# A change to a kernel

A Trainium2 kernel in raw Bass. Each change is traced through the code before it is run; then its result is given, and at the end why.

## The inputs

From the reference program:

~~~python
D_MODEL = 1024
BATCH = 1
SEQ = 256
DEPTH = 1
DEC_BATCH = 8
DEC_SEQ = 1
PAST_LEN = 2048
PAGE_SIZE = 128
HEAD_DIM = 64
ATT_HEADS = 8
ATT_W = ATT_HEADS * HEAD_DIM
MEM_HEADS = 4
MEM_W = MEM_HEADS * HEAD_DIM
CONV_W = D_MODEL // 4
MIX_W = ATT_W + CONV_W + MEM_W
PROJ_W = 3 * ATT_W + MEM_W + 3 * CONV_W
N_MEM = 256
CONV_K = 3
MOBA_BLOCK = 256
MOBA_TOPK = 3
Q_BLOCK = 128
N_EXPERTS = 32
TOP_K = 4
D_FF = D_MODEL
SWIGLU_LIMIT = 7.0
SWIGLU_ALPHA = 1.702
EXPERT_BLOCK = 128
LN_EPS = 1e-5
DN_ALPHA = (2 * DEPTH) ** 0.25
DN_BETA = (8 * DEPTH) ** -0.25
kernel_name = 'moba_shortconv_memxattn_moe_step'
~~~

The reference program's inputs, by name, type and shape:

~~~text
x_prompt: float32 [1, 256, 1024]
x_sample: float32 [8, 1, 1024]
cache_k: float32 [1, 160, 128, 8, 64]
cache_v: float32 [1, 160, 128, 8, 64]
cache_mem_k: float32 [1, 8, 256, 4, 64]
cache_mem_v: float32 [1, 8, 256, 4, 64]
state_conv: float32 [1, 8, 2, 256]
page_table: int32 [8, 16]
mem_prompt: float32 [1, 256, 1024]
w_in: float32 [1, 1024, 2560]
w_mem_kv: float32 [1, 1024, 512]
w_conv: float32 [1, 3, 256]
g_mix: float32 [1, 1024]
w_out: float32 [1, 1024, 1024]
ln1_g: float32 [1, 1024]
ln1_b: float32 [1, 1024]
w_router: float32 [1, 1024, 32]
b_router: float32 [1, 32]
w_gate_up: float32 [1, 32, 1024, 2048]
b_gate_up: float32 [1, 32, 2048]
w_down: float32 [1, 32, 1024, 1024]
b_down: float32 [1, 32, 1024]
ln2_g: float32 [1, 1024]
ln2_b: float32 [1, 1024]
~~~

## The kernel

This version passes the check below. Parts that the changes do not touch are left out, as marked.

~~~python
from contextlib import ExitStack
import concourse.bass as bass
from concourse import mybir
ALU = mybir.AluOpType
ACT = mybir.ActivationFunctionType
AX = mybir.AxisListType
F32 = mybir.dt.float32
BF16 = mybir.dt.bfloat16
I32 = mybir.dt.int32
U32 = mybir.dt.uint32
BIG = 1.0e30
PARTS = 128
# ... lines 13 to 19 left out
def layer_kernel(nc, x_prompt, x_sample, cache_k, cache_v, cache_mem_k, cache_mem_v, state_conv, page_table,
# ... lines 21 to 41 left out
    E = w_router.shape[2]
    FF = w_down.shape[2]
# ... lines 44 to 53 left out
    STAGED = 3
# ... lines 55 to 65 left out
    with ctx:
# ... lines 67 to 73 left out
        RA = sb("pages_a", [PARTS, PAGES * AW])
# ... lines 75 to 86 left out
        block_table = sb("block_table", [1, ENTRIES + E + 3], I32)
# ... lines 88 to 147 left out
        staged = RA[:, 0:STAGED * 2 * FF].rearrange("p (k n) -> p k n", k=STAGED)
        assert STAGED * 2 * FF <= 6 * D
# ... lines 150 to 301 left out
        table_ready, parts_ready = sem("block_table"), sem("sample_parts")
# ... lines 303 to 322 left out
        stage_in, STAGE_IN = (w_q_in, w_k_in, w_v_in)[0:STAGED], 16
        dn_in = [sem(f"down_in{k}") for k in range(DK)]
        dve_n, pool_n = Counter(sem("dve_step")), Counter(sem("pool_step"))
# ... lines 326 to 339 left out
        def back_count(b):
            return BACK_ORDER.index(b) + 1
        def spans(mem):
            return ((0, NP), (NP, 2 * NP)) if mem else ((0, PARTS), (PARTS, PARTS + NP))
        K_HALF = [1, 1] + [b % 2 for b in range(2, NS)]
        def ring_total(b):
            return 16 * (K_HALF.count(b % 2) + b // 2 + 1)
        LOGIT_BANK = [bank[3], bank[5], bank[6], bank[7]]
        MEM_BANK = [bank[0], bank[1], bank[0], bank[1]]
        def keys_total(b):
            return 16 * K_HALF[:b + 1].count(K_HALF[b])
        def masked_count(b):
            return b + 1 + b // 4
        def columns_of(pe, quad):
            pe.wait_ge(om_ready, masked_count(4 * quad + 3) + 1)
            for j in range(4):
                at_col = 320 + j * NS + 4 * quad
                last = pe.matmul(bank[5][:, at_col:at_col + 4], o_masked[:, quad, j * PARTS:(j + 1) * PARTS], row_sel,
                                 start=True, stop=True)
            last.then_inc(oc_ready, 1)
        def ln_square(c):
            return gate_up_w[:, 0, 0:D]
        block = ctx.enter_context(nc.Block())
        @block.sync
        def _(sp):
            sp.dma_start(x_rows[:, 0:2, :], x_prompt[0].rearrange("(c p) d -> p c d", p=PARTS)).then_inc(x_in, 16)
            sp.dma_start(x_rows[0:NS, 2, :], x_sample[:, 0, :]).then_inc(x_in, 16)
            w_in_k = w_in[0].rearrange("(k p) n -> p k n", p=PARTS)
            sp.dma_start(w_in_a[:, :, 0:512], w_in_k[:, :, 0:512]).then_inc(w_q_in, 16)
            sp.dma_start(w_in_b, w_in_k[:, :, 2048:2560]).then_inc(w_ch_in, 16)
            sp.dma_start(mem_rows, mem_prompt[0].rearrange("(c p) d -> p c d", p=PARTS)).then_inc(mem_in, 16)
            sp.dma_start(w_mem, w_mem_kv[0].rearrange("(k p) n -> p k n", p=PARTS)).then_inc(w_mem_in, 16)
            sp.wait_ge(ring_in[1][1], 16)
            sp.dma_start(w_in_a[:, :, 512:1024], w_in_k[:, :, 512:1024]).then_inc(w_k_in, 16)
            sp.dma_start(w_in_a[:, :, 1024:1536], w_in_k[:, :, 1024:1536]).then_inc(w_v_in, 16)
            sp.dma_start(w_in_a[:, :, 1536:2048], w_in_k[:, :, 1536:2048]).then_inc(w_m_in, 16)
            sp.wait_ge(tile_ready, tile_no[("proj", CB + 1)] + 1)
            sp.wait_ge(ring_in[1][1], keys_total(NS - 1))
            sp.wait_ge(back_multiplied, 2 * 4)
            sp.dma_start(w_o, w_out[0].rearrange("(j p) n -> p j n", p=PARTS)).then_inc(w_out_in, 16)
            sp.wait_ge(back_multiplied, 2 * 5)
            sp.dma_start(ln1_gain, ln1_g[0][None, :].broadcast_to([PARTS, D])).then_inc(ln1_in, 16)
            sp.dma_start(ln1_bias, ln1_b[0][None, :].broadcast_to([PARTS, D])).then_inc(ln1_in, 16)
            def load_memory_keys(i):
                sp.dma_start(mem_k[i].rearrange("p b g c -> p b (g c)"),
                             cache_mem_k[0, 2 * i:2 * i + 2].rearrange("b (p g) h d -> p b (g h d)", p=PARTS)).then_inc(mem_kv_in, 16)
            sp.wait_ge(pv_ready, NU)
            sp.wait_ge(rows_stored, 16 * 6)
            for i in range(4):
                load_memory_keys(i)
            sp.wait_ge(conv_turned, 1)
            sp.dma_start(mem_v.rearrange("p b g c -> p b (g c)"),
                         cache_mem_v[0].rearrange("b (p g) h d -> p b (g h d)", p=PARTS)).then_inc(w_mem_in, 16)
            sp.wait_ge(ptt_ready, 1)
            for r in range(3):
                sp.dma_start(bias_left[r * E:(r + 1) * E, 0:2 * FF], b_gate_up[0]).then_inc(bias_in, 16)
            gu_k = w_gate_up[0].rearrange("e (k p) n -> e p k n", p=PARTS)
            dn_k = w_down[0].rearrange("e (k p r) n -> e p k (r n)", p=PARTS, r=2)
            sp.wait_ge(unit_read, 2 * (NS - 1))
            for part in range(2):
                sp.wait_ge(ring_in[(NS - 1) % 2][part], ring_total(NS - 1))
            sp.dma_start(ln2_gain, ln2_g[0][None, :].broadcast_to([PARTS, D])).then_inc(ln2_in, 16)
            sp.dma_start(ln2_bias, ln2_b[0][None, :].broadcast_to([PARTS, D])).then_inc(ln2_in, 16)
            sp.wait_ge(pieces_ready, 3)
            def load_gate_up(*tiles_k):
                for k in tiles_k:
                    sp.dma_start(gate_up_w[:, k, :], gu_k[0, :, k, :]).then_inc(gu_in[k], 16)
            def load_down(*tiles_k):
                for k in tiles_k:
                    sp.dma_start(down_tiles[:, k, :], dn_k[0, :, k, :]).then_inc(dn_in[k], 16)
            sp.wait_ge(mpv_done, 1)
            load_down(*range(at_scores // (2 * D)))
            load_gate_up(3)
            sp.wait_ge(unit_read, 2 * NS)
            sp.wait_ge(pv_done, NS)
            load_down(*range(at_scores // (2 * D), DK))
            sp.wait_ge(oc_copied, 2)
            sp.wait_ge(conv_stored, 16 * 2)
            load_gate_up(2)
            sp.wait_ge(proj_ready, 3)
# ... lines 420 to 425 stand in the diff
                for k in range(first, KC):
                    sp.wait_ge(gu_used, last * KC + (k + 1))
                    sp.dma_start(gate_up_w[:, k, :],
                                 gu_k[bass.ds(e, 1), :, k, :].rearrange("a p n -> (a p) n")).then_inc(gu_in[k], 16)
                for k in range(DK):
# ... lines 431 to 437 stand in the diff
                    sp.dma_start(staged[:, k, :],
                                 gu_k[bass.ds(e, 1), :, k, :].rearrange("a p n -> (a p) n")).then_inc(stage_in[k], 16)
                load_expert(e, STAGED)
            last_no = sp.value_load(n_blocks[0:1, 1:2], min_val=E - 1, max_val=MAX_BLOCKS - 1)
            sp.wait_ge(gu_used, last_no * KC + 4)
            sp.dma_start(bias_down, b_down[0]).then_inc(down_bias_in, 16)
            for c in range(2):
                sp.wait_ge(y_ready, c + 1)
                sp.dma_start(y_prompt[0, c * PARTS:(c + 1) * PARTS, :], x_rows[:, c, :]).then_inc(out_done, 16)
            sp.wait_ge(y_ready, 3)
            sp.dma_start(y_sample[:, 0, :], x_rows[0:NS, 2, :]).then_inc(out_done, 16)
            sp.wait_ge(out_done, 16 * 4)
            sp.wait_ge(rows_stored, 16 * 6)
            sp.wait_ge(conv_stored, 16 * 2)
        @block.tensor
        def _(pe):
            def tile_wait(i):
                if i >= 4:
                    pe.wait_ge(tile_copied, i - 3)
            def copied(t):
                pe.wait_ge(tile_copied, tile_no[t] + 1)
            def spread(b):
                if b == 1:
                    pe.wait_ge(page_rows_ready, 1)
                if b >= 2:
                    pe.wait_ge(front_scored, b - 1)
                    pe.wait_ge(query_kept, b - 1)
                pe.matmul(bank[6 + b % 2][:, :], row_pick(b), q_new, start=True, stop=True).then_inc(qb_ready, 1)
            def row_pick(b):
                return ident[0:NS, b:b + 1].broadcast_to([NS, PARTS])
            pe.wait_ge(consts_made, IDENT_MADE)
            pe.wait_ge(consts_made, PAGE_HOT_MADE)
            pe.wait_ge(page_f_ready, 1)
            pe.matmul(bank[7][:, 0:NS], page_hot, page_nos, start=True, stop=True).then_inc(page_spread, 1)
            for i, (kind, n) in enumerate(tiles):
                out = bank[i % 4]
                tile_wait(i)
                if kind == "small":
                    if n == 0:
                        pe.wait_ge(smalls_in, 48)
                        last = pe.transpose(out[:, 0:KC], stage[0:KC, 0:PARTS], ident[0:KC, 0:KC])
                    elif n == 1:
                        for j in range(2):
                            last = pe.transpose(out[:, j * 3:j * 3 + 3], stage[0:3, 256 + j * 128:384 + j * 128], ident[0:3, 0:3])
                    else:
                        for j in range(2):
                            last = pe.transpose(out[:, j * 16:j * 16 + 16], stage[0:16, 512 + j * 128:640 + j * 128],
                                                ident[0:16, 0:16])
                elif kind == "xt":
                    pe.wait_ge(x_in, 32)
                    for c in range(3):
                        rows = PARTS if c < 2 else NS
                        last = pe.transpose(out[:, c * PARTS:c * PARTS + rows],
                                            x_rows[0:rows, c, n * PARTS:(n + 1) * PARTS], ident[0:rows, 0:rows])
                elif kind == "proj":
                    pe.wait_ge(w_q_in if n < CK else w_k_in if n < CV else w_v_in if n < CM else w_m_in if n < CC else w_ch_in, 16)
                    copied(("xt", KC - 1))
                    for k in range(KC):
                        w = w_in_a[:, k, n * PARTS:(n + 1) * PARTS] if n < 16 else \
                            w_in_b[:, k, (n - 16) * PARTS:(n - 15) * PARTS]
                        last = pe.matmul(out[:, 0:T], w, x_cols[:, k, :], start=(k == 0), stop=(k == KC - 1))
                elif kind == "mt":
                    pe.wait_ge(mem_in, 16)
                    for c in range(2):
                        last = pe.transpose(out[:, c * PARTS:(c + 1) * PARTS],
                                            mem_rows[:, c, n * PARTS:(n + 1) * PARTS], ident[:, :])
                elif kind == "mkv":
                    pe.wait_ge(w_mem_in, 16)
                    copied(("mt", KC - 1))
                    for k in range(KC):
                        last = pe.matmul(out[:, 0:NMEM], w_mem[:, k, n * PARTS:(n + 1) * PARTS], mem_x[:, k, :],
                                         start=(k == 0), stop=(k == KC - 1))
                elif kind in ("qs", "ks", "vs", "qms"):
                    first, chunks = {"qs": (CQ, 4), "ks": (CK, 4), "vs": (CV, 4), "qms": (CM, 2)}[kind]
                    copied(("proj", first + chunks - 1))
                    for j in range(chunks):
                        last = pe.transpose(out[0:NS, j * PARTS:(j + 1) * PARTS], p_cols[:, first + j, NP:T], ident[:, :])
                else:
                    copied(("mkv", 3))
                    for j in range(4):
# ... lines 518 to 855 left out
            pe.wait_ge(table_ready, 1)
# ... lines 857 to 889 left out
            with pe.Fori(0, MAX_BLOCKS // 4) as group:
# ... lines 891 to 928 left out
        def _(act):
# ... lines 930 to 1107 left out
            act.wait_ge(table_ready, 1)
# ... lines 1109 to 1131 left out
            with act.Fori(0, MAX_BLOCKS // 4) as group:
# ... lines 1133 to 1146 left out
        def _(pool):
# ... lines 1148 to 1199 left out
                elif b < 2:
                    pool.wait_ge(back_scored, back_count(NS - 2 + b))
                else:
                    pool.wait_ge(unit_read, 2 * (b - 2) + part + 1)
                load_part(rows_v, b, b % 2, part)
            def multiply_back(b, q):
                pool.wait_ge(ring_in[K_HALF[b]][1], keys_total(b))
                pool.wait_ge(query_kept, b + 1)
                pages = ring[K_HALF[b]][:, q * 4 * AW:(q + 1) * 4 * AW].rearrange("p (g n) -> p g n", g=4)
                pool.tensor_tensor(pages, pages, q_wide[b % 4].unsqueeze(1).broadcast_to([PARTS, 4, AW]), ALU.mult)\
                    .then_inc(back_multiplied, 1)
            pool.wait_ge(page_rows_ready, 1)
            load_keys(0, 0)
            load_keys(0, 1)
            multiply_back(0, 2)
            multiply_back(0, 3)
            load_keys(1, 0)
            pool.wait_ge(tile_copied, tile_no[("proj", CQ + 3)] + 1)
            for h in range(HEADS):
                last = pool.tensor_scalar(head_slope_eye[:, h, :], ident, -2.0 ** (-8.0 * (h + 1) / HEADS), None, ALU.mult)
            last.then_inc(consts_made, 1)
            load_keys(1, 1)
            load_keys(2, 0)
            multiply_back(1, 2)
            load_keys(3, 0)
            multiply_back(1, 3)
            load_keys(2, 1)
            load_keys(4, 0)
            load_keys(3, 1)
            multiply_back(2, 2)
            multiply_back(2, 3)
            load_keys(5, 0)
            multiply_back(3, 2)
            multiply_back(3, 3)
            load_keys(6, 0)
            load_keys(4, 1)
            load_keys(5, 1)
            multiply_back(4, 2)
            multiply_back(4, 3)
            load_keys(7, 0)
            multiply_back(5, 2)
            multiply_back(5, 3)
            load_keys(6, 1)
            load_values(0, 0)
            load_keys(7, 1)
            multiply_back(6, 2)
            multiply_back(6, 3)
            load_values(1, 0)
            pool.wait_ge(tile_copied, len(tiles))
            iota(logits, [[1, PAGES], [PAGES, PARTS]], base=-PAST).then_inc(consts_made, 1)
            u = p_cols[:, CC:CC + 2, :]
            step(pool.tensor_tensor(u, u, p_cols[:, CH:CH + 2, :], ALU.mult))
            for j in range(2):
                o = o_cols[:, OCONV + j, 0:NP]
                t = p_cols[:, CH + j, 0:NP]
                step(pool.tensor_scalar(o, u[:, j, 0:NP], w_cols[:, j, 2:3], None, ALU.mult))
                for back in (1, 2):
                    step(pool.tensor_scalar(t[:, 0:NP - back], u[:, j, 0:NP - back], w_cols[:, j, 2 - back:3 - back], None,
                                            ALU.mult))
                    step(pool.tensor_tensor(o[:, back:NP], o[:, back:NP], t[:, 0:NP - back], ALU.add))
                step(pool.tensor_tensor(o, o, p_cols[:, CB + j, 0:NP], ALU.mult))
                so_, ts = o_cols[:, OCONV + j, NP:T], c_s[:, j, :]
                step(pool.tensor_scalar(so_, u[:, j, NP:T], w_cols[:, j, 2:3], None, ALU.mult))
                for back in (1, 2):
                    step(pool.tensor_scalar(ts, s_cols[:, j, :, 2 - back], w_cols[:, j, 2 - back:3 - back], None, ALU.mult))
                    step(pool.tensor_tensor(so_, so_, ts, ALU.add))
                step(pool.tensor_tensor(so_, so_, p_cols[:, CB + j, NP:T], ALU.mult))
                if j == 0:
                    load_values(1, 1)
            pool.sem_inc(conv_done, 1)
            load_values(0, 1)
            def load_router():
                pool.wait_ge(mem_scored, 2)
                pool.dma_start(w_r, w_router[0].rearrange("(p k) e -> p k e", p=PARTS)).then_inc(router_in, 16)
                pool.dma_start(br_row, b_router[0][None, :].broadcast_to([PARTS, E])).then_inc(router_in, 16)
            for b in range(2, NS):
                if b == 3:
                    load_router()
                for part in range(2):
                    load_values(b, part)
# ... lines 1280 to 1286 stand in the diff
                left = x_left[0:rows]
                for piece in range(3):
                    whole = x_rows[0:rows, c, :] if piece == 0 else left
                    split = x_pieces[c][piece][0:rows]
                    step(pool.tensor_copy(split, whole))
                    if piece < 2:
                        step(pool.tensor_tensor(left, whole, split, ALU.subtract))
            for piece in (1, 2):
                step(pool.tensor_copy(sample_packed[32 * piece:32 * piece + NS, :], x_pieces[2][piece][0:NS]))
# ... lines 1296 to 1305 stand in the diff
        def _(dve):
            def step(instruction):
                dve.wait_ge(dve_n.sem, dve_n.on(instruction))
            dve.wait_ge(consts_made, ROWI_MADE)
            step(dve.tensor_scalar(rowi[:, 1:2], rowi[:, 0:1], HEADS - 1, None, ALU.bitwise_and))
            step(dve.tensor_scalar(rowi[:, 2:3], rowi[:, 0:1], 3, 3, ALU.logical_shift_right, ALU.bitwise_and))
            step(dve.tensor_scalar(rowi[:, 3:4], rowi[:, 0:1], 5, None, ALU.logical_shift_right))
            step(dve.tensor_scalar(rowi[:, 4:5], rowi[:, 0:1], 3, None, ALU.bitwise_and))
            step(dve.tensor_scalar(rowi[:, 5:6], rowi[:, 0:1], 2, 7, ALU.logical_shift_right, ALU.bitwise_and))
            step(dve.tensor_scalar(rowi[:, 6:7], rowi[:, 0:1], 3, None, ALU.logical_shift_right))
            step(dve.tensor_scalar(rowi[:, 7:8], rowi[:, 0:1], 31, None, ALU.bitwise_and))
            step(dve.tensor_scalar(rowi[:, 8:9], rowi[:, 0:1], 6, None, ALU.logical_shift_right))
            step(dve.tensor_copy(row_f, rowi[:, :]))
            dve.wait_ge(pages_in, 16)
            dve.tensor_copy(page_nos, page_of[:, :]).then_inc(page_f_ready, 1)
            dve.wait_ge(page_spread, 1)
            step(dve.tensor_scalar(page_f, bank[7][:, 0:NS], float(PARTS // PAGES), row_f[:, 1:2], ALU.mult, ALU.add))
            for i in range(2):
                step(dve.tensor_scalar(page_rows_f[:, :, i], page_f, 2.0, float(i), ALU.mult, ALU.add))
            dve.tensor_copy(page_row[:, :], page_rows_f.rearrange("p b i -> p (b i)")).then_inc(page_rows_ready, 1)
            dve.wait_ge(const_ready, 1)
            step(dve.tensor_scalar(hot8, iota8, row_f[:, 1:2], None, ALU.is_equal))
            step(dve.tensor_tensor(slope8, slope8, hot8, ALU.mult))
            step(dve.tensor_reduce(slope, slope8, AX.X, ALU.add))
            step(dve.tensor_scalar(row_sel, iota8[:, 0:4], row_f[:, 2:3], None, ALU.is_equal))
            step(dve.tensor_scalar(sum_groups, iota8, 32.0 - NS, row_f[:, 7:8], ALU.add, ALU.is_equal))
            step(dve.tensor_scalar(grp_sel, iota8[:, 0:4], row_f[:, 3:4], None, ALU.is_equal))
            step(dve.tensor_scalar(q_sel, iota8[:, 0:2], 4.0, row_f[:, 3:4], ALU.mult, ALU.add))
            step(dve.tensor_scalar(q_sel, q_sel, row_f[:, 5:6], None, ALU.is_equal))
            for q in range(2):
                step(dve.tensor_scalar(hot4[:, q, :], iota8[:, 0:MHEADS], row_f[:, 4:5], q_sel[:, q:q + 1],
                                       ALU.is_equal, ALU.mult))
            step(dve.tensor_scalar(dsel, iota8[0:ROWS], row_f[0:ROWS, 6:7], None, ALU.is_equal))
            def page_quarter(b, q):
                return ring[K_HALF[b]][:, q * 4 * AW:(q + 1) * 4 * AW]
            def multiply(b, q):
                dve.wait_ge(ring_in[K_HALF[b]][q // 2], keys_total(b))
                if q == 0:
                    dve.wait_ge(*((query_kept, b + 1) if b < KEPT else (qb_ready, b + 1)))
                pages = page_quarter(b, q).rearrange("p (g n) -> p g n", g=4)
                step(dve.tensor_tensor(pages, pages, bank[6 + b % 2][:, :].unsqueeze(1).broadcast_to([PARTS, 4, AW]), ALU.mult))
            def reduce(b, q):
                if q >= 2 and b < KEPT:
                    dve.wait_ge(back_multiplied, 2 * b + q - 1)
                last = dve.tensor_reduce(scores[:, 4 * q:4 * q + 4, b * HEADS:(b + 1) * HEADS],
                                         page_quarter(b, q).rearrange("p (g h d) -> p g h d", g=4, h=HEADS), AX.X, ALU.add)
                if q % 2 == 1:
                    last.then_inc((front_scored, back_scored)[q // 2], 1)
            def unit_visit(i):
                if 1 <= i <= NU:
                    n = i - 1
                    dve.wait_ge(exp_done, 2 * (n + 1))
                    if n >= 2:
                        dve.wait_ge(norm_done, n - 1)
                    dve.reciprocal(row_inv[:, n % 2, :], row_sum[:, n % 2, :]).then_inc(inv_ready, 1)
                if i < NU:
                    dve.wait_ge(sc_ready, i + 1)
                    if units[i][0]:
                        last = dve.tensor_reduce(neg_max[:, i % 2, :], bank[i % 2][:, :].rearrange("p (c k) -> p c k", c=2), AX.X,
                                                 ALU.max, negate=True)
                    else:
                        for c, (a, z) in enumerate(spans(False)):
                            last = dve.tensor_reduce(neg_max[:, i % 2, c:c + 1], bank[i % 2][:, a:z], AX.X, ALU.max, negate=True)
                    last.then_inc(mx_ready, 1)
            def own_scores():
                dve.wait_ge(tile_copied, len(tiles))
                own_prod = gate_up_w[0:NS, 2, 2 * AW:3 * AW]
                step(dve.tensor_tensor(own_prod, q_new, k_new, ALU.mult))
                step(dve.tensor_reduce(so, own_prod.rearrange("p (h d) -> p h d", h=HEADS), AX.X, ALU.add))
                dve.tensor_tensor(so_spread.rearrange("p (b h) -> p b h", b=NS), delta8.rearrange("p (b h) -> p b h", b=NS),
                                  so.unsqueeze(1).broadcast_to([NS, NS, HEADS]), ALU.mult).then_inc(so_ready, 1)
            def keep_own():
                dve.wait_ge(own_ready, 1)
                dve.tensor_copy(own, bank[3][0:ROWS, 0:1]).then_inc(own_kept, 1)
            def score_front(b):
                for q in range(2):
                    multiply(b, q)
                    reduce(b, q)
            def score_back(b):
                for q in (2, 3):
# ... lines 1386 to 1684 left out
            dve.tensor_copy(n_blocks[:, 1:2], block_ef[:, E - 1:E]).then_inc(table_ready, 1)
# ... lines 1686 to 1696 left out
            dve.wait_ge(table_ready, 1)
# ... lines 1698 to 1722 left out
            with dve.Fori(0, MAX_BLOCKS // 4) as group:
# ... lines 1724 to 1776 left out
~~~

## The check

Each version is built for the chip and then run in the instruction-level simulator with its race detector on. The run must end, and the outputs must be finite and agree with the reference within bounds. A version can fail by a data race, a semaphore race, a deadlock, NaN or inf, wrong values, a read of memory that it has not written, or a refusal by the build. The simulator fills memory that was never written with NaN and refuses most reads of bytes that still belong to an earlier tile. The race detector takes semaphore waits and drains, with what follows from them, as order. Queue order serves between TensorE's matmuls and transposes, except in the row-tile case below; on another engine it does not order a compute instruction's write after an earlier compute instruction's read, whatever the distance. It also counts as data races, when nothing orders them, two engines on one PSUM bank and 32-partition quadrant, reads included; two matmuls from different row tiles of one tiling mode into one bank and quadrant; and two Pool instructions in which different Q7 cores both read or both write the same 16 partitions, the cores being counted from each operand's start partition. A wait on an engine's compute instruction covers its earlier compute instructions. Most reads of SBUF or PSUM bytes last written under another tensor's name are refused, padding included.

## Change 1, to the kernel above

~~~diff
--- before.py
+++ after.py
@@ -420,6 +420,8 @@
             load_gate_up(4, 5, 6, 7)
             sp.wait_ge(x1_ready, 3)
             load_gate_up(0, 1)
+            for k in range(STAGED):
+                sp.dma_start(staged[:, k, :], gu_k[1, :, k, :]).then_inc(stage_in[k], 16)
             sp.wait_ge(table_ready, 1)
             def load_expert(e, first):
                 last = sp.value_load(last_block[0:1, bass.ds(e - 1, 1)], min_val=0, max_val=MAX_BLOCKS - 1)
@@ -431,7 +433,7 @@
                     sp.wait_ge(dn_used, last * DK + (k + 1))
                     sp.dma_start(down_tiles[:, k, :],
                                  dn_k[bass.ds(e, 1), :, k, :].rearrange("a p n -> (a p) n")).then_inc(dn_in[k], 16)
-            load_expert(1, 0)
+            load_expert(1, STAGED)
             with sp.Fori(2, E) as e:
                 for k in range(STAGED):
                     sp.wait_ge(gu_in[k], e * 16)
@@ -1280,7 +1282,6 @@
             pool.wait_ge(x1_ready, 3)
             iota(block_iota, [[1, ENTRIES]]).then_inc(consts_made, 1)
             pool.wait_ge(lg_ready, 2)
-            pool.wait_ge(table_ready, 1)
             step(pool.memset(work[0:PACKED, 5 * AW:5 * AW + HALF], 0.0))
             for c in range(3):
                 rows = PARTS if c < 2 else NS
@@ -1296,10 +1297,10 @@
             pool.sem_inc(rows_split, 1)
             step(pool.memset(sums_room, 0.0))
             pool.sem_inc(sum_added, 8)
-            with pool.Fori(2, E) as e:
+            with pool.Fori(1, E) as e:
                 last = pool.value_load(last_block[0:1, bass.ds(e - 1, 1)], min_val=0, max_val=MAX_BLOCKS - 1)
                 for k in range(STAGED):
-                    pool.wait_ge(stage_in[k], e * 16 + (STAGE_IN - 16))
+                    pool.wait_ge(stage_in[k], e * 16 + STAGE_IN)
                     pool.wait_ge(gu_used, last * KC + (k + 1))
                     pool.tensor_copy(gate_up_w[:, k, :], staged[:, k, :]).then_inc(gu_in[k], 16)
         @block.vector
~~~

### Trace

1. The hunks, in order.
 - SP: after `load_gate_up(0, 1)` three DMAs bring expert 1's tiles 0 to 2 into `staged[:, k, :]`, with `stage_in[k]` +16, before `sp.wait_ge(table_ready, 1)`.
 - SP: `load_expert(1, 0)` becomes `load_expert(1, STAGED)`, so direct loads of expert 1 cover `gate_up_w` tiles 3 to 7.
 - Pool: `pool.wait_ge(table_ready, 1)` goes, ahead of the `work` memset and the row splits.
 - Pool: the loop starts at 1, and the `stage_in[k]` threshold becomes `e * 16 + STAGE_IN`.

2. Does the staging count still match? `stage_in` is `w_q_in`, `w_k_in`, `w_v_in`, each raised to 16 by its `w_in` load. Expert 1 lifts each to 32, expert 2 to 48, expert 31 to 528. Pool waits for 1*16+16 = 32, then 48, a middle trip e=16 for 272, and the last for 31*16+16 = 528. These agree. The earlier increment is complete before the next is issued: SP passes `x1_ready` 3, which depends on the projections that waited for 16.

3. Does `gu_in[k]` still match for k = 0..2? Expert 0's DMA gives 16, Pool's copy for e=1 gives 32, e=2 gives 48. SP's wait at e=2 is `gu_in[k] >= 32`, now met by Pool's copy of expert 1. That completion also shows `staged[:, k, :]` has been read, so overwriting it with expert 2 is ordered. At e=31 the wait is 496, met by Pool's e=30 copy. Tiles 3 to 7 remain DMA-fed for every expert. No count is missing or double.

4. Can the loop deadlock? For e=1 Pool needs `stage_in` 32, issued without dependence on Pool's loop, and `gu_used >= last*8 + k+1`, raised by PE on expert 0's last block, whose tiles came from the preliminary loads. SP's `load_expert(1, STAGED)` waits for the same kind of count. No cycle appears in the printed lines.

5. Shape and space: `staged` is 3*2*1024 = 6144 columns of `RA`, which has 16*512 = 8192. `gu_k[1, :, k, :]` is [128, 2048], equal to one staged tile. Whole-row runs of the last dimension are legal for this HWDGE copy, and no allocation grows.

6. Is `RA[:, 0:6144]` free when the new DMAs start? Formerly the first staged write came after `table_ready` and after `gu_in[k]` 32. Now it follows only `x1_ready` 3 plus SP's earlier waits. The page ring's users are finished by `unit_read` 2*NS and `pv_done` NS; other names placed in `RA` are in lines left out. This place stays open.

7. What did the removed Pool wait protect? `pool.value_load(last_block[0:1, bass.ds(e - 1, 1)], ...)` is the loop's first instruction, before `stage_in` and `gu_used`. At e=1 it reads word 0 of `last_block`. The DVE's table work ends in `dve.tensor_copy(n_blocks[:, 1:2], block_ef[:, E - 1:E]).then_inc(table_ready, 1)`; SP, PE and ACT wait for that semaphore, and SP does so just before its own `last_block` loads.

8. Does another Pool wait supply that order? Going back from the load: `sum_added` and `rows_split` are increments by Pool, and `step` waits are Pool's own counter. The nearest remaining waits are `lg_ready` 2 and `x1_ready` 3. Pool makes `block_iota`, of ENTRIES elements, just before the `lg_ready` wait. By name and place `lg_ready` announces logits, from which the routing table is still to be computed; its producer is left out. The `stage_in` wait comes later, and its e=1 DMA is itself issued before SP's `table_ready` wait. The Trainium skill describes engines as independent, synchronised only by semaphores, so the long splits on Pool are elapsed time and no order.

9. Effects of this gap: if DVE writes first, the read is still unordered; if Pool arrives first, it reads an unwritten table word. The earlier `work` memset and splits likewise lose their order after DVE's routing, though their aliasing is not printed.

10. Weighing: semaphore arithmetic closes, while the `last_block` read against the DVE write lacks an edge on every schedule. A race report is the expected first failure. An uninitialised read is the alternative if Pool's splits finish sooner than the routing, and the early `RA` write is a second possible race.

Verdict before the run: it fails with a data race (chance of passing: 7 in 100).

### Result

The version failed with a data race.

~~~text
RaceCondition: Single-core race (core 0)
READ(block_table) without proper synchronization with prior op WRITE(block_table) which is DVE instruction #233, but this READ is only synchronized with DVE instructions through #198.
Prior Instruction I-3467 : DVE TensorCopy wait:S[dve_step]>=114 out=[dt.int32@block_table_set+66:[[101, 1], [1, 32]]] in=[dt.float32@small_set+272:[[912, 1], [1, 32]]]  update:S[dve_step]++1
Current Instruction I-2942 :  PL TensorLoad out=[R[Pool_tmp_load_block_table_2935]] in=[dt.int32@block_table_set:R[Pool_tmp_2940][[101, 1], [1, 1]], dt.int32@block_table_set:R[Pool_tpb_base_hi][[101, 1], [1, 1]]] 
~~~

## Trying a fix

Steps 7 and 8 found this: Pool's `TensorLoad` I-2942 reads `block_table` ordered only through DVE #198, while writer I-3467 is #233. Pool needs `table_ready` before `value_load`; waiting just before `Fori` supplies it once and leaves the splits early.

~~~diff
--- before.py
+++ after.py
@@ -1298,4 +1298,5 @@
             step(pool.memset(sums_room, 0.0))
             pool.sem_inc(sum_added, 8)
+            pool.wait_ge(table_ready, 1)
             with pool.Fori(1, E) as e:
                 last = pool.value_load(last_block[0:1, bass.ds(e - 1, 1)], min_val=0, max_val=MAX_BLOCKS - 1)
~~~

The wait orders every `last_block` load after the DVE's table writes, as on SP, and changes no count. DVE reaches `table_ready` without the loop, so no cycle appears. The first run met no earlier report from the `work` memset, the splits or the early `staged` DMAs, although #233 had already run. A hidden conflict in `RA` or after the table remains the main risk, and it weighs less than that evidence. Chance of passing: 85 in 100.

The patched version passed the check.

The run confirms that the one wait before the loop closes the race; the patched version was not run on a chip. It cures the fault and leaves the splits, memsets and expert 1's staging DMAs free to start before the table is ready. On Pool, only the loop waits for it: its `value_load`, its waits and its copies into `gate_up_w`. The forecast's "DVE reaches `table_ready` without the loop" rests partly on left-out DVE lines, though the passing run bears it out. No second place needed mending.

## Why change 1 failed

Before the change, `pool.wait_ge(table_ready, 1)` ahead of the row splits protected the load at the head of the loop as well. The write that the message names fills 32 words from offset 66 of `block_table`, one for each expert, and the load was ordered after none of it. The rule is in the Trainium skill's architecture page: engines are independent and synchronize only through semaphores. On a chip (not run) Pool could load a stale block number, wait for the wrong `gu_used` count, and overwrite weights early or stall.

The trace in hindsight. The verdict was right. Steps 7 and 8 decided it: the load precedes the loop's waits, and no remaining Pool wait reaches the table. Step 2 has a false number: expert 31 lifts `stage_in` to 512, and Pool waits for 31*16+16 = 512, not 528; the two sides still agree, so its conclusion stands. Step 8 inferred the meaning of `lg_ready` from its name, its producer being left out; the run confirms that it falls short. Step 6 left the early write to `RA` open, and step 9 the lost order of the `work` memset and splits; the patched version keeps both early and passes, which settles them for the simulator only. Step 10's second possible race is therefore not seen there.

To carry over. When a semaphore wait is removed so that work may start earlier, list every later read and write that relied on it, on that engine and on engines that it signals, and check that another wait still orders each one. Include register loads at the head of a loop, which run before the loop's own waits.
